# A change to a kernel

A Trainium2 kernel in Tile. Each change is traced through the code before it is run; then its result is given, and at the end why.

## The inputs

From the reference program:

~~~python
D_MODEL = 1024
BATCH = 1
SEQ = 512
DEPTH = 1
RET_HEADS = 4
RET_DK = 64
RET_DV = 128
RET_QK = RET_HEADS * RET_DK
RET_V = RET_HEADS * RET_DV
CHUNK = 128
FOX_HEADS = 8
FOX_DH = 64
FOX_W = FOX_HEADS * FOX_DH
Q_BLOCK = 128
D_FF = -(-8 * D_MODEL // (3 * 256)) * 256
ROPE_BASE = 10000.0
EPS = 1e-6
IN_SIZES = (RET_QK, RET_QK, RET_V, RET_V, FOX_W, FOX_W, FOX_W, FOX_HEADS, D_MODEL, D_MODEL)
IN_COLS = sum(IN_SIZES)
kernel_name = "hybrid_retention_fox_gated_block"
_drawn_inputs = setup_inputs
def setup_inputs(seed: int = 0) -> dict:
    key = jax.random.key(seed)
    ks = jax.random.split(key, 16)
    f32 = jnp.float32
    nrm = lambda k, shp: jax.random.normal(k, shp, f32)
    L = DEPTH
    return {
        "x": nrm(ks[0], (BATCH, SEQ, D_MODEL)),
        "g_mix": 1.0 + 0.02 * nrm(ks[1], (L, D_MODEL)),
        "w_in": nrm(ks[2], (L, D_MODEL, IN_COLS)) * D_MODEL ** -0.5,
        "b_forget": 1.0 + 0.5 * nrm(ks[3], (L, FOX_HEADS)),
        "g_ret_norm": 1.0 + 0.02 * nrm(ks[4], (L, RET_V)),
        "w_ret_o": nrm(ks[5], (L, RET_V, D_MODEL)) * RET_V ** -0.5,
        "g_fox_q": 1.0 + 0.02 * nrm(ks[6], (L, FOX_DH)),
        "g_fox_k": 1.0 + 0.02 * nrm(ks[7], (L, FOX_DH)),
        "w_fox_o": nrm(ks[8], (L, FOX_W, D_MODEL)) * FOX_W ** -0.5,
        "w_out": nrm(ks[9], (L, D_MODEL, D_MODEL)) * D_MODEL ** -0.5,
        "g_ffn": 1.0 + 0.02 * nrm(ks[10], (L, D_MODEL)),
        "w_gate": nrm(ks[11], (L, D_MODEL, D_FF)) * D_MODEL ** -0.5,
        "w_up": nrm(ks[12], (L, D_MODEL, D_FF)) * D_MODEL ** -0.5,
        "w_down": nrm(ks[13], (L, D_FF, D_MODEL)) * D_FF ** -0.5,
    }
def setup_inputs(seed=0):
    import zlib
    import numpy as np
    out = dict(_drawn_inputs(seed))
    spreads = {}
    factors = {'g_mix': 3.226, 'g_ret_norm': 8.0, 'g_fox_q': 8.0, 'g_fox_k': 8.0, 'g_ffn': 11.645}
    for name, (base, spread) in spreads.items():
        noise = np.random.default_rng([zlib.crc32(name.encode()), seed]).standard_normal(out[name].shape)
        drawn = base * np.exp(spread * noise) if base else spread * noise
        out[name] = __import__('jax').numpy.asarray(drawn.astype(out[name].dtype))
    for name, factor in factors.items():
        out[name] = (out[name] * factor).astype(out[name].dtype)
    return out
~~~

## The kernel

This version passes the check below. Parts that the changes do not touch are left out, as marked.

~~~python
from contextlib import ExitStack
import numpy as np
import concourse.bass as bass
import concourse.tile as tile
from concourse import mybir
from concourse._compat import with_exitstack
F32 = mybir.dt.float32
F32R = mybir.dt.float32r
I32 = mybir.dt.int32
BF16 = mybir.dt.bfloat16
AF = mybir.ActivationFunctionType
ALU = mybir.AluOpType
AX = mybir.AxisListType
P = 128
D = 1024
S = 512
NT = S // P
NK = D // P
RH, RDK, RDV = 4, 64, 128
FH, FD = 8, 64
DFF = 2816
NF = DFF // P
EPS = 1e-6
MM3 = 3 / 2400.0
WARM = 8 * (512,) + 3 * (128,)
NEG = -1e30
PAD_CST, PAD_FTOK, PAD_SM = 104, 104, 32
C_GMIX = 0
C_GFFN = C_GMIX + NK
C_BF = C_GFFN + NK
C_GQ = C_BF + FH
C_GK = C_GQ + 1
C_ZETA = C_GK + 1
C_GCH = C_ZETA + RH
C_EARLY = C_GCH + 2
T_ID = 0
T_TRI = T_ID + P
T_MASK = T_TRI + P
C_TAB = T_MASK + P
C_COS = 0
C_SIN = C_COS + NT * 2 * 32
C_DEC = C_SIN + NT * 2 * 32
C_GRET = C_DEC + RH * P
C_XI = C_GRET + RH * RDV
C_LATE = C_XI + 2 * P
@with_exitstack
def block_kernel(ctx: ExitStack, tc, x, xT, c_early, c_tab, c_late, w_qf, w_tok, w_vg, w_a, w_y, w_o, w_gu, w_gl, w_dn, w_dh, out):
    nc = tc.nc
    PS = bass.MemoryType.PSUM
# ... lines 50 to 52 left out
    def after(ins, prev):
        tc.add_manual_dep(ins.ins, prev.ins.name, mybir.DependencyInfo(mybir.DependencyClass.NoSync, mybir.DependencyReason.DATA), reason="order")
    def in_order(ins):
        if pinned[0]:
            if pinned[1] is not None:
                after(ins, pinned[1])
            pinned[1] = ins
    def move(to, src):
        ins = nc.sync.dma_start(out=to, in_=src)
        if moves[0]:
            if moves[1] is not None:
                after(ins, moves[1])
            moves[1] = ins
        return ins
    moves = [False, None]
    def mm(o, **kw):
        in_order(nc.tensor.matmul(o, **kw))
    def turn(o, src):
        in_order(nc.tensor.transpose(out=o, in_=src, identity=ident))
    def f32(ap):
        return ap.bitcast(F32)
    cst = tc.alloc_tile_pool(name="cst", bufs=1, side="left")
    wp = tc.alloc_tile_pool(name="wp", bufs=1, side="left")
    ftok = tc.alloc_tile_pool(name="ftok", bufs=1, side="left")
    rtok = tc.alloc_tile_pool(name="rtok", bufs=1, side="left")
    drp = tc.alloc_tile_pool(name="drp", bufs=1, space=bass.MemoryType.DRAM)
    rwk = tc.alloc_tile_pool(name="rwk", bufs=2, side="left")
    sm = ctx.enter_context(tc.tile_pool(name="sm", bufs=2, side="right"))
    hp = tc.alloc_tile_pool(name="hp", bufs=1, side="right")
    bp = tc.alloc_tile_pool(name="bp", bufs=1, side="right")
    ps = tc.alloc_tile_pool(name="ps", bufs=2, space=PS)
    def bank(tag):
        return ps.tile([P, 512], F32, name=tag, tag=tag, bufs={"acc": 4, "sc": 2, "tp": 2}[tag])
    ce = cst.tile([P, C_EARLY], F32, name="ce")
    ss1 = cst.tile([P, NT], F32, name="ss1")
    rstd1 = cst.tile([P, NT], F32, name="rstd1")
    ones = cst.tile([P, P], F32, name="ones")
    gq = cst.tile([P, 1], F32, name="gq")
    r1 = cst.tile([P, S], F32, name="r1")
    cst.tile([P, PAD_CST], F32, name="pad")
    sm.tile([P, PAD_SM], F32, name="pad", tag="pad", bufs=1)
    warm = rwk.tile([P, 512], BF16, name="warm")
    nc.vector.memset(warm, 0.0)
    cold = sm.tile([P, 2], F32, name="cold", tag="cold", bufs=1)
    nc.gpsimd.memset(cold, 0.0)
    ctab = cst.tile([P, C_TAB], F32, name="ctab")
    ident, tri, mask = (ctab[:, o:o + P] for o in (T_ID, T_TRI, T_MASK))
    def rsqrt(dst, ss, inv_n, shape, nm, pool=None, behind=None):
        v = (pool or sm).tile(shape, F32, name=nm + "v", tag=nm + "v", bufs=1 if pool else 2)
        yi = (pool or sm).tile(shape, I32, name=nm + "y", tag=nm + "y", bufs=1 if pool else 2)
        a = (pool or sm).tile(shape, F32, name=nm + "a", tag=nm + "a", bufs=1 if pool else 2)
# ... lines 104 to 116 left out
    WU, WP = 1056, 1152
    RAW, WB, SG, PT, CBUF = 2, 3, 14, 2, 2
    RF, CF, PF, SF, LAG = (5.72, 4.64, 5.6, 4.6, 11.2), (3.0, 2.0, 2.26, 4.0), 5.9, (0.63, 0.83, 1.57, 1.4), 2
    VF, TAIL = 1.8, 2.2
    raw_pools, part_pools, turns = [wp] * RAW, [wp] * WB, [0, 0]
    def next_pool(pools, n):
        pool = pools[turns[n] % len(pools)]
        turns[n] += 1
        return pool, pools.count(pool)
    def load_w(src, width=1024):
        pool, bufs = next_pool(raw_pools, 0)
        raw = pool.tile([P, WU if pool is wp else 1024], F32, name="raw", tag="raw", bufs=bufs)
        load_w.last = move(raw[:, :width], src)
        return raw
    def split_raw(raw, width=1024):
        pool, bufs = next_pool(part_pools, 1)
        h = pool.tile([P, WP if pool is wp else 1024], F32R, name="wh", tag="wh", bufs=bufs)
        l = pool.tile([P, WP if pool is wp else 1024], F32R, name="wl", tag="wl", bufs=bufs)
        split_raw.last = (nc.scalar.copy(out=h[:, :width], in_=raw[:, :width]),
                          tt(out=l[:, :width], in0=raw[:, :width], in1=f32(h)[:, :width], op=ALU.subtract))
        return h, l
    def split_w(src, width=1024):
        h, l = split_raw(begun.pop(0) if begun else load_w(src, width), width)
        if coming:
            begun.append(load_w(*coming.pop(0)))
        return h, l
    begun, coming = [], []
    def gmix(k):
        return ce[:, C_GMIX + k:C_GMIX + k + 1]
    def gffn(k):
        return ce[:, C_GFFN + k:C_GFFN + k + 1]
    def three(o, sh, sl, mh, ml, first, last):
        mm(o, lhsT=sh, rhs=mh, start=first, stop=False)
        mm(o, lhsT=sh, rhs=ml, start=False, stop=False)
        mm(o, lhsT=sl, rhs=mh, start=False, stop=last)
    def split_ps(src, h, l):
        nc.scalar.copy(out=h, in_=src)
        tt(out=l, in0=src, in1=f32(h), op=ALU.subtract)
    xh = hp.tile([P, NK, S], F32R, name="xh")
    xl = hp.tile([P, NK, S], F32R, name="xl")
    xf = [rtok.tile([P, 4, S], F32, name="xf", tag=f"rtok{i}") for i in range(2)]
    xs = [ftok.tile([P, 2, D], F32, name="xs", tag=n) for n in ("qf", "kf")]
    raws = [wp.tile([P, WU], F32, name="raw", tag="raw", bufs=RAW) for u in range(2)]
    spare = ftok.tile([P, 2, 1024], F32, name="spare", tag="vf")
    raws += [spare[:, u, :] for u in range(2)]
    first_units = [[wp.tile([P, WP], F32R, name=n, tag=n, bufs=WB) for n in ("wh", "wl")] for u in range(4)]
    for k in range(NK):
# ... lines 164 to 170 left out
        if k == 2:
            for load in loads:
                tc.add_manual_dep(load.ins, head.ins.name, mybir.DependencyInfo(mybir.DependencyClass.Sync, mybir.DependencyReason.DATA), reason="the first two pairs of tiles come alone")
# ... lines 174 to 194 left out
    blocks = [bp.tile([P, 2, 1024], F32, name=f"blk{b}") for b in range(4)]
    def load_block(b):
        for v in range(2):
            nc.sync.dma_start(out=blocks[b][:, v, :], in_=w_vg[b, v])
# ... lines 199 to 208 left out
    cl = rtok.tile([P, C_LATE], F32, name="cl")
    nc.sync.dma_start(out=cl, in_=c_late)
    nc.gpsimd.memset(ones, 1.0)
    nc.gpsimd.tensor_scalar_mul(gq, ce[:, C_GQ:C_GQ + 1], FD ** -0.5)
    gk = ce[:, C_GK:C_GK + 1]
    def broadcast_cols(r, dst, wide=None, behind=None):
        pb = bank("tp")
        if wide is not None:
            one = nc.vector.tensor_copy(out=wide, in_=r.rearrange("p (t o) -> p t o", o=1).broadcast_to([P, NT, P]))
            if behind is not None:
                after(one, behind)
        for t in range(NT):
            if wide is None:
                rb = sm.tile([P, P], F32, name="rb", tag="rb")
                ts(out=rb, in0=ones, scalar1=r[:, t:t + 1], scalar2=None, op0=ALU.mult)
            turn(pb[:, t * P:(t + 1) * P], rb if wide is None else wide[:, t, :])
        nc.scalar.copy(out=dst, in_=pb)
    def tok_group(src, evac, cuts=(512,), done=(), behind=None):
        u = 0
        for c, w in enumerate(cuts):
            accs = [bank("acc") for _ in range(NT)]
            kpu = 1024 // (w // 256 * 256)
            for k in range(NK):
                if k % kpu == 0:
                    h, l = done[u] if u < len(done) else split_w(src(u, w * kpu), w * kpu)
                    if behind is not None and u == len(done):
                        after(split_raw.last[0], behind)
                    u += 1
# ... lines 237 to 243 left out
    def run(gen):
        for _ in gen:
            pass
    class Fill:
        def __init__(self, *gens):
            self.gens, self.debt = list(gens), 0.0
        def step(self):
            while self.gens:
                c = next(self.gens[0], None)
                if c is not None:
                    return c
                self.gens.pop(0)
            return None
        def __call__(self, us):
            self.debt += us
            while self.debt > 0:
                c = self.step()
                if c is None:
                    self.debt = 0.0
                else:
                    self.debt -= c
        def until(self, left):
            while len(self.gens) > left:
                self.step()
    def evac_to(dst, func):
        def f(t, c, acc):
            act(out=dst[:, t, :], in_=acc, func=func, scale=rstd1[:, t:t + 1])
        return f
    rz = rtok.tile([P, NT, 512], F32, name="rz", tag="rz")
    def unit(group):
        return lambda u, width: w_tok[group, u]
    B12, B11, B21, B22 = blocks
    xv = [f.rearrange("p (j o) t -> p j o t", o=2) for f in xf]
    HS = S // 2
    A11, A12, A21, A22 = ((0, 0), (1, 0), (0, HS), (1, HS))
    sums = ftok.tile([P, 2, 4, HS], F32, name="sums", tag="vf")
    def x_sum(n, p, q, op, behind=None):
        for i in range(2):
            to = sums[:, n, 2 * i:2 * i + 2, :]
            p_, q_ = (to if b is None else xv[i][:, :, b[0], b[1]:b[1] + HS] for b in (p, q))
            one = tt(out=to, in0=p_, in1=q_, op=op)
            if behind is not None:
                after(one, behind)
        h = bp.tile([P, 4, HS], F32R, name="sh", tag="sh", bufs=2)
        l = bp.tile([P, 4, HS], F32R, name="sl", tag="sl", bufs=2)
        split_to_parts(sums[:, n], h, l)
        return lambda j, tp: tuple(f[:, j, tp * P:(tp + 1) * P] for f in (h, l))
    def split_to_parts(src, h, l):
        nc.scalar.copy(out=h, in_=src)
        tt(out=l, in0=src, in1=f32(h), op=ALU.subtract)
    def x_block(b):
        return lambda j, tp: tuple(f[:, 2 * j + b[0], b[1] + tp * P:b[1] + (tp + 1) * P] for f in (xh, xl))
    def halves_of(block, add=None, behind=None):
        parts = []
        for v in range(2):
            if add is not None:
                one = tt(out=block[:, v, :], in0=block[:, v, :], in1=add[:, v, :], op=ALU.add)
                if behind is not None:
                    after(one, behind)
            parts.append(split_raw(block[:, v, :]))
        return parts
    def products(os, parts, stat, new, by_bank=False):
        steps = [(j, tp) for j in range(4) for tp in range(2)]
        for j, tp in sorted(steps, key=lambda s: s[1]) if by_bank else steps:
            h, l = parts[j // 2]
            cs = slice(j % 2 * 512, j % 2 * 512 + 512)
            sh, sl = stat(j, tp)
            for n, (a, b) in enumerate(((sh, h), (sl, h), (sh, l))):
                mm(os[tp], lhsT=a, rhs=b[:, cs], start=new and j + n == 0, stop=j == 3 and n == 2, skip_group_check=not new)
    def squares(t, behind):
        junk = ftok.tile([P, D], BF16, name="junk", tag="sq", bufs=1)
        one = act(out=junk, in_=xs[t // 2][:, t % 2, :], func=AF.Square, accum_out=ss1[:, t:t + 1])
        after(one, behind)
        return one
    def add_to(block, v, other, behind=None):
        one = tt(out=block[:, v, :], in0=block[:, v, :], in1=other[:, v, :], op=ALU.add)
        if behind is not None:
            after(one, behind)
# ... lines 322 to 325 left out
    s1 = x_sum(0, A21, A22, ALU.subtract)
    sq = squares(1, squares(0, split_raw.last[0]))
    b11_low = split_raw.last[1]
    add_to(B11, 0, B12)
    add_to(B11, 1, B12, b11_low)
    t1 = [split_raw(B11[:, 0, :])]
    after(split_raw.last[0], sq)
    sq = squares(3, squares(2, split_raw.last[0]))
    t1.append(split_raw(B11[:, 1, :]))
    after(split_raw.last[0], sq)
    t1_low = split_raw.last[1]
    us = [ftok.tile([P, 4, 512], F32, name="u", tag=n) for n in ("qf", "kf")]
# ... lines 338 to 342 left out
    def queue(ins):
        after(ins, turn_of[0])
        turn_of[0] = ins
        return ins
    def half(block, v):
        parts = split_raw(block[:, v, :])
        queue(split_raw.last[1])
        return parts
    def sum_half(block, v, other):
        queue(tt(out=block[:, v, :], in0=block[:, v, :], in1=other[:, v, :], op=ALU.add))
    def x_parts(n, p, q, op):
        for i in range(2):
            to = sums[:, n, 2 * i:2 * i + 2, :]
            p_, q_ = (to if b is None else xv[i][:, :, b[0], b[1]:b[1] + HS] for b in (p, q))
            queue(tt(out=to, in0=p_, in1=q_, op=op))
    def x_low(n):
        h = bp.tile([P, 4, HS], F32R, name="sh", tag="sh", bufs=2)
        l = bp.tile([P, 4, HS], F32R, name="sl", tag="sl", bufs=2)
        nc.scalar.copy(out=h, in_=sums[:, n])
        queue(tt(out=l, in0=sums[:, n], in1=f32(h), op=ALU.subtract))
        return lambda j, tp: tuple(f[:, j, tp * P:(tp + 1) * P] for f in (h, l))
# ... lines 364 to 370 left out
        after(nc.scalar.copy(out=us[tp][:, 3, :], in_=z_[tp]), b3_cast)
# ... lines 372 to 384 left out
    x_parts(0, None, A12, ALU.add)
    t3.append(half(B12, 1))
    products(x_, t3, s3, False)
    for tp in range(2):
        nc.scalar.copy(out=us[tp][:, 2, :], in_=x_[tp])
    b6 = [half(B22, 0)]
    s4 = x_low(0)
    b6.append(half(B22, 1))
    products(z_, b6, s4, False)
    wide = ftok.tile([P, NT, P], F32, name="wide", tag="sq", bufs=1)
    vr = rtok.tile([P, NT, 512], F32, name="vr", tag="rtok0")
    gs = rtok.tile([P, NT, 512], F32, name="gs", tag="rtok1")
# ... lines 397 to 405 left out
    def act_queue(ins):
        after(ins, turn_act[0])
        turn_act[0] = ins
    def scaled(o, bank_, t):
        act_queue(act(out=o, in_=bank_, func=AF.Copy, scale=rstd1[:, t:t + 1]))
    def gate_of(t):
        act_queue(act(out=gs[:, t, :], in_=gs[:, t, :], func=AF.Silu, scale=rstd1[:, t:t + 1]))
# ... lines 413 to 426 left out
    orp = tc.alloc_tile_pool(name="orp", bufs=1, side="right")
    sgp = tc.alloc_tile_pool(name="sgp", bufs=1, side="right")
    orh = orp.tile([P, RH, S], F32R, name="orh")
    orl = orp.tile([P, RH, S], F32R, name="orl")
# ... lines 431 to 437 left out
    fox = {}
    def ret_rotate(t):
        z5 = rz[:, t, :].rearrange("p (a h s d) -> p a h s d", a=2, h=RH, s=2)
        z1, z2 = z5[:, :, :, 0, :], z5[:, :, :, 1, :]
        c = cosv[:, t].broadcast_to([P, 2, RH, 32])
        s = sinv[:, t].broadcast_to([P, 2, RH, 32])
        rot = rwk.tile([P, 512], F32, name="rot", tag="rot")
        r5 = rot.rearrange("p (a h s d) -> p a h s d", a=2, h=RH, s=2)
        ta = rwk.tile([P, 2, RH, 32], F32, name="ta", tag="ta", bufs=1)
        tb = rwk.tile([P, 2, RH, 32], F32, name="tb", tag="tb", bufs=1)
        first = gp.tensor_tensor(out=ta, in0=z1, in1=c, op=ALU.mult)
        if t == 0:
            tc.add_manual_dep(first.ins, last_low.ins.name, mybir.DependencyInfo(mybir.DependencyClass.Sync, mybir.DependencyReason.DATA), reason="GpSimd's part comes behind most of the sums")
        gp.tensor_tensor(out=tb, in0=z2, in1=s, op=ALU.mult)
        gp.tensor_tensor(out=r5[:, :, :, 0, :], in0=ta, in1=tb, op=ALU.subtract)
        td = rwk.tile([P, 2, RH, 32], F32, name="td", tag="ta", bufs=1)
        tcc = rwk.tile([P, 2, RH, 32], F32, name="tcc", tag="tb", bufs=1)
# ... lines 455 to 457 left out
        kz = rwk.tile([P, 256], F32, name="kz", tag="kz")
        last = gp.tensor_tensor(out=kz.rearrange("p (h d) -> p h d", h=RH), in0=rot[:, 256:512].rearrange("p (h d) -> p h d", h=RH),
                         in1=ce[:, C_ZETA:C_ZETA + RH].rearrange("p (h o) -> p h o", o=1).broadcast_to([P, RH, RDK]), op=ALU.mult)
        ret[t].update(rot=rot, kz=kz, rotated=last)
    def ret_turn(t):
        rot = ret[t]["rot"]
        rT = rwk.tile([P, 6, P], F32, name="rT", tag="rT")
        pt = bank("tp")
        for j in range(4):
            turn(pt[:, j * P:(j + 1) * P], rot[:, j * P:(j + 1) * P])
        nc.scalar.copy(out=rT[:, 0:4, :], in_=pt.rearrange("p (j q) -> p j q", j=4))
        tt(out=rT[:, 4:6, :], in0=rT[:, 0:2, :], in1=xiT, op=ALU.mult)
        ret[t].update(rT=rT)
    def ret_scores(t):
        rT, kz = ret[t]["rT"], ret[t]["kz"]
        sT = rwk.tile([P, 512], F32, name="sT", tag="sT")
        sps = [bank("tp") for e in range(2)]
        for e, sp in enumerate(sps):
            rows = slice(e * 64, (e + 1) * 64)
            for a in range(2):
                mm(sp[:, a * P:(a + 1) * P], lhsT=rT[rows, 2 + a, :], rhs=rT[rows, a, :], start=True, stop=True)
            tt(out=sT[:, e * 256:(e + 1) * 256], in0=sp[:, 0:256], in1=dec[:, e * 256:(e + 1) * 256], op=ALU.mult)
        ret[t].update(sT=sT)
        if t < NT - 1:
            kv = (ret[t - 1]["o"][0] if t else bank("sc"))[:, 256:512]
            for h in range(RH):
                rows = slice((h % 2) * 64, (h % 2 + 1) * 64)
                mm(kv[rows, (h // 2) * P:(h // 2 + 1) * P], lhsT=kz[:, h * RDK:(h + 1) * RDK], rhs=vr[:, t, h * P:(h + 1) * P], start=True, stop=True)
            sn = rwk.tile([P, 2, P], F32, name="sn", tag="sn")
            if t == 0:
# ... lines 488 to 493 left out
    def ret_values(t):
        rT, sT = ret[t]["rT"], ret[t]["sT"]
        o = [bank("sc") for e in range(2)]
        pairs = [(e, a, slice(a * P, (a + 1) * P)) for e in range(2) for a in range(2)]
        for e, a, os in pairs:
            h = 2 * a + e
            mm(o[e][:, os], lhsT=sT[:, (2 * e + a) * P:(2 * e + a + 1) * P], rhs=vr[:, t, h * P:(h + 1) * P], start=t == 0 or a == 0, stop=t == 0, skip_group_check=t > 0)
        if t:
            for e, a, os in pairs:
                rows = slice(e * 64, (e + 1) * 64)
                mm(o[e][:, os], lhsT=rT[rows, 4 + a, :], rhs=ret[t]["st"][rows, a, :], start=False, stop=True, skip_group_check=True)
        ret[t].update(o=o)
    def ret_norm(t):
        o = ret[t]["o"]
        o = [o[h % 2][:, (h // 2) * P:(h // 2 + 1) * P] for h in range(RH)]
        mv = sm.tile([P, RH, 2], F32, name="mv", tag="mv")
        bs = sm.tile([P, RH, 6], F32, name="bs", tag="bs")
        r4 = sm.tile([P, RH], F32, name="r4", tag="r4")
# ... lines 512 to 517 left out
        og = rwk.tile([P, 512], F32, name="og", tag="og")
# ... lines 519 to 522 left out
    def ret_out(t):
        og = ret[t]["og"]
        after(gp.tensor_tensor(out=gs[:, t, :], in0=gs[:, t, :], in1=gret, op=ALU.mult), ret[1]["rotated"])
        tt(out=og, in0=og, in1=gs[:, t, :], op=ALU.mult)
        pt = bank("tp")
        for h in range(RH):
            turn(pt[:, h * P:(h + 1) * P], og[:, h * P:(h + 1) * P])
        tq = slice(t * P, (t + 1) * P)
        split_ps(pt.rearrange("p (h q) -> p h q", h=RH), orh[:, :, tq], orl[:, :, tq])
    vf = ftok.tile([P, NT, FH * FD], F32, name="vf", tag="vf")
    qf = ftok.tile([P, NT, FH * FD], F32, name="qf", tag="qf")
    kf = ftok.tile([P, NT, FH * FD], F32, name="kf", tag="kf")
    fz = ftok.tile([P, NT, FH], F32, name="fz")
    def head_norm(z):
        s8 = sm.tile([P, NT, FH], F32, name="s8", tag="s8")
        def one(t):
            sq = ftok.tile([P, 512], F32, name="sq", tag="sq", bufs=1)
            act(out=sq, in_=z[:, t, :], func=AF.Square)
            nc.vector.tensor_reduce(out=s8[:, t, :], in_=sq.rearrange("p (h d) -> p h d", h=FH), axis=AX.X, op=ALU.add)
            if t == NT - 1:
                r8 = sm.tile([P, NT, FH], F32, name="r8", tag="r8")
                rsqrt(r8.rearrange("p t h -> p (t h)"), s8.rearrange("p t h -> p (t h)"), 1.0 / FD, [P, NT * FH], "n8")
                for u in range(NT):
                    z3 = z[:, u, :].rearrange("p (h d) -> p h d", h=FH)
                    gp.tensor_tensor(out=z3, in0=z3, in1=r8[:, u, :].rearrange("p (h o) -> p h o", o=1).broadcast_to([P, FH, FD]), op=ALU.mult)
                normed.append(z)
        return one
    normed = []
    qnorm, knorm = head_norm(qf), head_norm(kf)
    def evac_qf(t, c, acc):
        sc = rstd1[:, t:t + 1]
        act(out=qf[:, t, c * 256:c * 256 + 256], in_=acc[:, 0:256], func=AF.Copy, scale=sc)
        if c:
            fox["fz"] = stt(out=fz[:, t, :], in0=acc[:, 256:264], scalar=sc, in1=ce[:, C_BF:C_BF + FH], op0=ALU.mult, op1=ALU.add)
            qnorm(t)
    def evac_kf(t, c, acc):
        act(out=kf[:, t, :], in_=acc, func=AF.Copy, scale=rstd1[:, t:t + 1])
        knorm(t)
    def fox_bias(h):
        cb = fwk.tile([P, S], F32, name="cb", tag="cb", bufs=CBUF)
        move(cb, cd[h:h + 1, :].broadcast_to([P, S]))
        return cb
    ra, rb = slice(0, FD), slice(FD, P)
    TRI, PSQ = (0, 3, 5, 6), 2
    def turn_heads(z, ts_=range(NT)):
        if 0 in ts_:
            turn_heads.sq = rtok.tile([P, 4, 4, NT, 32], F32, name="zsq", tag="rz")
        for t in ts_:
            nc.vector.transpose(out=turn_heads.sq.rearrange("p b a t j -> p a b t j")[:, :, :, t, :], in_=z[:, t, :].rearrange("p (a b j) -> p a b j", a=4, b=4))
    def put_heads(z, sq, name):
        zd = drp.tile([4, 32, 4, 512], F32, name="zd", tag="zd" + name)
        zt = z.rearrange("p t f -> p (t f)").rearrange("p (u c j) -> p u c j", c=4, j=32)
        for c in range(4):
            put = nc.sync.dma_start(out=zd[:, :, c, :].rearrange("b j x -> j b x"), in_=sq[32 * c:32 * c + 32].rearrange("p b a t j -> p b (a t j)"))
            after(put, load_w.last)
        for c in range(4):
            nc.sync.dma_start(out=zt[:, :, c, :], in_=zd[:, :, c, :].rearrange("b j (u i) -> (b j) u i", i=32))
    def turn_q():
        if normed and "rotated" in ret[NT - 1]:
            if "q" not in fox:
                turn_heads(qf)
            elif fox["q"] == 2:
                put_heads(qf, turn_heads.sq, "q")
            fox["q"] = fox.get("q", 0) + 1
    def fox_prep(a, e, part):
        r, o = ((ra, rb), (rb, ra))[e]
        z, g = ((kf, gk), (qf, gq))[part]
        zr, gr = z[r, a, :], g[r]
        h = fwk.tile([P, S], F32R, name=("tk", "tq")[part], tag=f"{('tk', 'tq')[part]}{e}", bufs=1)
        act(out=h[r], in_=zr, func=AF.Copy, scale=gr)
        to = h[o] if part else kls[e][r]
        stt(out=to, in0=zr, scalar=gr, in1=f32(h)[r], op0=ALU.mult, op1=ALU.subtract)
        fox[("k", "q")[part], e] = h
    def fox_twice(e):
        r, o = ((ra, rb), (rb, ra))[e]
        move(f32(fox["k", e])[o], f32(fox["k", e])[r])
    def fox_scores(a, e, i):
        tq, tk, kl = fox["q", e], fox["k", e], kls[e]
        if i == NT - 1:
            fox["cb"] = fox["bias"].pop(0)
            if e == 0:
                fox["rs", a] = sm.tile([P, 2, NT], F32, name="rs", tag="rs", bufs=2)
        cb = fox["cb"]
        n = (i + 1) * P
        m = max(n, 256)
        qs = slice(i * P, n)
        gp.tensor_tensor(out=cb[:, qs], in0=cb[:, qs], in1=mask, op=ALU.add)
        sc = bank(("sc", "tp")[i % 2])
        mm(sc[:, :m], lhsT=tq[:, qs], rhs=tk[:, :m], start=True, stop=False)
        mm(sc[:, :m], lhsT=tq[:, qs], rhs=kl[:, :m], start=False, stop=True)
        pr = fwk.tile([P, n], F32, name="pr", tag=f"pr{i}", bufs=1)
        nm = sm.tile([P, 1], F32, name="nm", tag="nm", bufs=4)
        nc.vector.tensor_tensor_reduce(out=pr[:, :n], in0=cb[:, :n], in1=sc[:, :n], scale=-1.0, scalar=3e38,
                                       op0=ALU.add, op1=ALU.min, accum_out=nm)
        fox["last"] = act(out=pr[:, :n], in_=pr[:, :n], func=AF.Exp, scale=-1.0, bias=nm, accum_out=fox["rs", a][:, e, i:i + 1])
        fox["pr", a, e, i] = pr
    def fox_turn(a, e, i):
        if i == NT - 1:
            fox["sq"] = fwk.tile([P, 4, 10, 32], F32, name="psq", tag="psq", bufs=PSQ)
        pr, to = fox["pr", a, e, i], fox["sq"].rearrange("p b c j -> p c b j")
        squares_ = pr.rearrange("p (k b j) -> p k b j", b=4, j=32)
        for k0, k1, step in ((0, min(i, 1), 3), (2, i, 1)):
            if k1 >= k0:
                c = TRI[k0] + i
                nc.vector.transpose(out=to[:, c:c + (k1 - k0) * step + 1:step], in_=squares_[:, k0:k1 + 1])
    def fox_put(a, e):
        pd = fox["pd"] = drp.tile([4, 32, 4, 320], F32, name="pd", tag=f"pd{e}")
        move(pd.rearrange("g m b x -> (g m) (b x)"), fox["sq"].rearrange("p b c j -> p (b c j)"))
        if e:
            ri = sm.tile([P, 2, NT], F32, name="ri", tag="ri", bufs=2)
            nc.vector.reciprocal(out=ri, in_=fox["rs", a])
            rd = fox["rd"] = drp.tile([2, NT, P], F32, name="rd", tag="rd")
            move(rd.rearrange("e i p -> p e i"), ri)
    def fox_get(a, e):
        pT = fox["pT", a, e] = fwk.tile([P, 4, 320], F32, name="pT", tag="pT", bufs=PT)
        for b in range(4):
            move(pT[32 * b:32 * b + 32], fox["pd"][:, :, b, :].rearrange("g m x -> m g x"))
        if e:
            rw = fox["rw", a] = fwk.tile([P, S], F32, name="rw", tag="rw", bufs=1)
            for h, rows in enumerate((ra, rb)):
                move(rw[rows], fox["rd"][h:h + 1].rearrange("o i p -> o (i p)").broadcast_to([FD, S]))
    def fox_values(a):
        av = bank("sc")
        o = av.rearrange("p (g i j) -> p g i j", g=4, i=NT)
        for k in range(NT):
            c = TRI[k] + k
            for e in range(2):
                mm(o[e * FD:(e + 1) * FD, :, k:, :].rearrange("p g i j -> p g (i j)"), lhsT=vf[:, k, (2 * a + e) * FD:(2 * a + e + 1) * FD],
                   rhs=fox["pT", a, e][:, :, 32 * c:32 * (c + NT - k)], start=k == 0, stop=k == NT - 1)
        o = o.rearrange("p g i j -> p i g j")
        tt(out=o, in0=o, in1=fox["rw", a].rearrange("p (i g j) -> p i g j", i=NT, g=4), op=ALU.mult)
        h, l = (f[:, a, :].rearrange("p (i g j) -> p i g j", i=NT, g=4) for f in (ofh, ofl))
        split_ps(o, h, l)
    def feat(src, nu, mh, ml, evac):
        accs = [bank("acc") for _ in range(2)]
        for k in range(4 * nu):
            if k % 4 == 0:
                h, l = split_w(src(k // 4))
            for m2 in range(2):
                fs = slice(k % 4 * 256 + m2 * P, k % 4 * 256 + m2 * P + P)
                three(accs[m2], h[:, fs], l[:, fs], mh[:, k, :], ml[:, k, :], k == 0, k == 4 * nu - 1)
                if k == 4 * nu - 1:
                    evac(m2, accs[m2])
                yield S * MM3
    sig = {}
    def gates(mp, which=(0, 1)):
        for g in which:
            def evac(m2, acc):
                sg = sgp.tile([P, S], F32, name="sg", tag="sg", bufs=SG)
                tt(out=sg, in0=acc, in1=r1, op=ALU.mult)
                sig[g, 2 * mp + m2] = sg
            yield from feat(lambda u: w_a[g, mp, u], 2, xh, xl, evac)
    def y_ret(mp):
        def evac(m2, acc):
            s0 = sig[0, 2 * mp + m2]
            after(act(out=s0, in_=s0, func=AF.Sigmoid), fox["last"])
            tt(out=s0, in0=acc, in1=s0, op=ALU.mult)
        yield from feat(lambda u: w_y[0, mp], 1, orh, orl, evac)
# ... lines 681 to 718 left out
    fa = ftok.tile([P, NT * FH], F32, name="fa")
    lf = ftok.tile([P, NT, FH], F32, name="lf")
    lff = lf.rearrange("p t h -> p (t h)")
    stt(out=fa, in0=fzf, scalar=-1.0, in1=fzf, op0=ALU.mult, op1=ALU.max)
    act(out=fa, in_=fa, func=AF.Exp, scale=-1.0)
    act(out=fa, in_=fa, func=AF.Ln, bias=1.0)
    stt(out=lff, in0=fzf, scalar=0.0, in1=fa, op0=ALU.min, op1=ALU.subtract)
    lp = ftok.tile([P, NT - 1, FH], F32, name="lp")
# ... lines 727 to 730 left out
    cps = bank("tp")
    mm(cps[:, :NT * FH], lhsT=tri, rhs=lff, start=True, stop=False)
    mm(cps[:, FH:NT * FH], lhsT=ones, rhs=lp.rearrange("p t h -> p (t h)"), start=False, stop=True)
    cs = ftok.tile([P, NT, FH], F32, name="cs")
    ftok.tile([P, PAD_FTOK], F32, name="pad")
    nc.vector.tensor_copy(out=cs, in_=cps[:, 0:NT * FH].rearrange("p (t h) -> p t h", t=NT))
    put_heads(kf, turn_heads.sq, "k")
    rwk.release()
    rtok.release()
    fill(CF[1])
    pc = bank("tp")
    for t in range(NT):
        turn(pc[0:FH, t * P:(t + 1) * P], cs[:, t, :])
    cT = ftok.tile([FH, S], F32, name="cT", tag="sq", bufs=1)
    nc.vector.tensor_scalar_mul(cT, pc[0:FH, :], -1.0)
    cd = drp.tile([FH, S], F32, name="cd")
    nc.sync.dma_start(out=cd, in_=cT)
    fwk = tc.alloc_tile_pool(name="fwk", bufs=2, side="left")
    ofp = tc.alloc_tile_pool(name="ofp", bufs=1, side="right")
    kls = [fwk.tile([P, S], F32R, name="kl", tag=f"kl{e}", bufs=1) for e in range(2)]
# ... lines 751 to 753 left out
    moves[0] = True
    fox["bias"] = [fox_bias(0)]
    for part in range(2):
        fox_prep(0, 0, part)
    fill(CF[3])
    fox_twice(0)
    fox["bias"].append(fox_bias(1))
    fill(PF)
    ofh = ofp.tile([P, 4, S], F32R, name="ofh")
    ofl = ofp.tile([P, 4, S], F32R, name="ofl")
    chain = [(a, e, i) for a in range(4) for e in range(2) for i in reversed(range(NT))]
    for s in range(len(chain) + 6):
        a, n = s // 8, s % 8
        if n < 2 and a < 4:
            fox_prep(a, 1, n)
        if n in (4, 5) and a < 3:
            fox_prep(a + 1, 0, n - 4)
        if n == 2 and a < 4:
            fox_twice(1)
        if n == 6 and a < 3:
            fox_twice(0)
        if s < len(chain):
            fox_scores(*chain[s])
            if n in (1, 5) and 2 * a + n // 4 + 2 < FH:
                fox["bias"].append(fox_bias(2 * a + n // 4 + 2))
        if n == 5 and a:
# ... lines 780 to 783 left out
        if n == 6 or n == 2 and a:
            fox_put(*chain[s - 6 + 3][:2])
        if n == 7 or n == 3 and a:
            fox_get(*chain[s - 7 + 3][:2])
        if LAG <= s < len(chain) + LAG:
            fox_turn(*chain[s - LAG])
        fill(SF[chain[s][2]] if s < len(chain) else TAIL)
    moves[0] = False
    pinned[0] = False
    fwk.release()
    ftok.release()
    mgp = tc.alloc_tile_pool(name="mgp", bufs=1, side="left")
    mgh = mgp.tile([P, NK, S], F32R, name="mgh")
    mgl = mgp.tile([P, NK, S], F32R, name="mgl")
    fill.until(0)
    for mp in range(4):
        if mp == 3:
            run(gates(mp, (1,)))
        ys = []
        run(feat(lambda u: w_y[1, mp], 1, ofh, ofl, lambda m2, acc: ys.append(acc)))
        for m2 in range(2):
            m = 2 * mp + m2
# ... lines 806 to 815 left out
    HT = S // 2
    xp = tc.alloc_tile_pool(name="xp", bufs=1, side="right")
    x1 = xp.tile([P, NK, S], F32, name="x1")
    xfh = [xp.tile([P, 7, HT], F32R, name="xfh", tag=f"xfh{j}") for j in range(4)]
    xfl = [xp.tile([P, 7, HT], F32R, name="xfl", tag=f"xfl{j}") for j in range(4)]
    s4 = xp.tile([P, 4, HT], F32, name="s4", tag="s4")
    wq = tc.alloc_tile_pool(name="wq", bufs=1, side="right")
    tmp = tc.alloc_tile_pool(name="tmp", bufs=1, side="left")
# ... lines 824 to 828 left out
    def split_x(j, at, f):
        cast = nc.scalar.copy(out=xfh[j][:, at, :], in_=f)
        tt(out=xfl[j][:, at, :], in0=f, in1=f32(xfh[j])[:, at, :], op=ALU.subtract)
        return cast
    def x_sums(j):
        fx = tmp.tile([P, 7, HT], F32, name="fx", tag="fx")
        for m2 in range(2):
            act(out=fx[:, 2 * m2:2 * m2 + 2, :], in_=x1[:, 2 * j + m2, :].rearrange("p (s t) -> p s t", s=2), func=AF.Copy, scale=gffn(2 * j + m2))
        tt(out=fx[:, S1, :], in0=fx[:, A21, :], in1=fx[:, A22, :], op=ALU.subtract)
        tt(out=fx[:, S2, :], in0=fx[:, S1, :], in1=fx[:, A11, :], op=ALU.subtract)
        tt(out=fx[:, S3, :], in0=fx[:, A11, :], in1=fx[:, A21, :], op=ALU.subtract)
        tt(out=s4[:, j, :], in0=fx[:, S2, :], in1=fx[:, A12, :], op=ALU.add)
        split_x(j, slice(S1, S3 + 1), fx[:, S1:S3 + 1, :])
    for mp in range(4):
        def evac_o(m2, acc):
# ... lines 844 to 851 left out
            else:
                sq2 = tmp.tile([P, S], F32, name="sq2", tag="sq2")
                act(out=sq2, in_=xn, func=AF.Square)
                gp.tensor_tensor(out=sqs, in0=sqs, in1=sq2, op=ALU.add)
        for n, _ in enumerate(feat(lambda u: w_o[mp, u], 2, mgh, mgl, evac_o)):
            if n == 8 and mp:
                x_sums(mp - 1)
    B12, B11, B21, B22 = range(4)
    GROUPS = [512] * 5 + [256]
    ring, fq = [0], None
    def pair_tile(pool, dt, name, tag):
        return pool.tile([P, 2, 1024], dt, name=name, tag=tag)
    def load_group(g, which):
        w = GROUPS[g]
        for b in which:
            block = pair_tile(fq if b == B21 and g % 2 else wq, F32, f"b{b}", "b2f" if b == B21 and g % 2 else f"b{b}")
            raws[g][b] = [block[:, v, :2 * w] for v in range(2)]
            for v in range(2):
                nc.sync.dma_start(out=raws[g][b][v], in_=w_gu[g, b, v] if w == 512 else w_gl[b, v])
    def ring_parts():
        i = ring[0] % 3
        ring[0] += 1
        hl = pair_tile(fq if i == 2 else wq, F32R, "ps", f"r{i}")
        return [hl[:, v, :] for v in range(2)]
    def part(raw, pinned_=True):
        w2 = raw.shape[-1]
        h, l = (f[:, :w2] for f in ring_parts())
        part.cast = nc.scalar.copy(out=h, in_=raw)
        low = tt(out=l, in0=raw, in1=f32(h), op=ALU.subtract)
        if pinned_:
            queue(low)
        else:
            turn_of[0] = low
        return h, l
    def sum_of(g, b, c, v):
        queue(tt(out=raws[g][b][v], in0=raws[g][b][v], in1=raws[g][c][v], op=ALU.add))
        return raws[g][b][v]
    def sums_in_parts(g, b, c):
        return [part(f) for f in [sum_of(g, b, c, v) for v in range(2)]]
    def gu(os, parts, slot, new, w, by=1):
        steps = [(j, tp) for j in range(4) for tp in range(2)]
        for j, tp in sorted(steps, key=lambda s: (s[0] // by, s[1], s[0])):
            h, l = parts[j // 2]
            cs = slice(j % 2 * w, j % 2 * w + w)
            sh, sl = (f[j][:, slot, tp * P:(tp + 1) * P] for f in (xfh, xfl))
            for n, (a, b) in enumerate(((sh, h), (sl, h), (sh, l))):
                mm(os[tp][:, :w], lhsT=a, rhs=b[:, cs], start=new and j + n == 0, stop=j == 3 and n == 2, skip_group_check=not new)
    HALF = 8
    parts_of = {}
    def h_tile(k):
        return pf[:, :, k, :]
    def prepare(k):
# ... lines 904 to 913 left out
        if n % 4 == 2:
            prepare.hl = wq.tile([P, 4, S], F32R, name="hl", tag="b2")
        hl = (xp.tile([P, 2, S], F32R, name="hl", tag="s4") if n % 4 == 0 else fq.tile([P, 2, S], F32R, name="hl", tag="b2f") if n % 4 == 1
# ... lines 917 to 923 left out
    def p_sums(j):
        fx = wq.tile([P, 4, HT], F32, name="fx", tag="b1")
        a11, a21, a12, a22 = (pf[:, s2, 2 * j + m2, :] for m2 in range(2) for s2 in range(2))
        after(tt(out=fx[:, 0, :], in0=a21, in1=a22, op=ALU.subtract), prepare.low)
        tt(out=fx[:, 1, :], in0=fx[:, 0, :], in1=a11, op=ALU.subtract)
        tt(out=fx[:, 2, :], in0=a11, in1=a21, op=ALU.subtract)
        tt(out=fx[:, 3, :], in0=fx[:, 1, :], in1=a12, op=ALU.add)
        after(split_x(j, A11, a11), prepare.last)
        split_x(j, slice(A12, A22 + 1), h_tile(2 * j + 1))
        split_x(j, slice(S1, S3 + 1), fx[:, 0:3, :])
        split_x(j, S4, fx[:, 3, :])
# ... lines 935 to 943 left out
    fq = tc.alloc_tile_pool(name="fq", bufs=1, side="left")
    fq.tile([P, 64], F32, name="pad")
# ... lines 946 to 949 left out
    def put_h(g, cs):
        for c in cs:
            pb = bank("tp")
            for t in range(NT):
                turn(pb[:, t * P:(t + 1) * P], hs[g][t][:, c * P:(c + 1) * P])
            nc.scalar.copy(out=h_tile(4 * g + c), in_=pb.rearrange("p (s t) -> p s t", s=2))
    SQUARES = range(5)
    def turn_squares(g, t, pinned_=True):
        to = squares[g, t // 2].rearrange("p b c t j -> p c b t j")[:, :, :, t % 2, :]
        turned = nc.vector.transpose(out=to, in_=hs[g][t].rearrange("p (c b j) -> p c b j", c=4, b=4))
        return queue(turned) if pinned_ else turned
    def place_of_squares(g, half):
        squares[g, half] = xp.tile([P, 4, 4, 2, 32], F32, name="squares", tag="s4")
    def put_squares(g, half, which=range(16)):
        for i in which:
            a, b = i // 4, i % 4
            to = pf[32 * b:32 * b + 32, half, 4 * g:4 * g + 4, :].rearrange("p c (t a j) -> p (c t) a j", t=2, a=4)
            nc.sync.dma_start(out=to[:, :, a, :], in_=squares[g, half][32 * a:32 * a + 32, b].rearrange("p c t j -> p (c t) j"))
    squares = {}
    us_all = [fq.tile([P, 4, 512], F32, name=f"us{tp}", tag=f"us{tp}") for tp in range(2)]
    pinned[0] = True
    for g, w in enumerate(GROUPS):
        def u_(tp, slot):
            if w == 512:
                return us_all[tp][:, slot, :]
            return us_all[tp][:, 1 + slot // 2 * 2, slot % 2 * w:slot % 2 * w + w]
        x_, z_, y_ = [bank("acc") for _ in range(2)], [bank("acc") for _ in range(2)], [bank("sc") for _ in range(2)]
        def keep(slot, os, behind=None):
            for tp in range(2):
                copy = nc.scalar.copy(out=u_(tp, slot), in_=os[tp][:, :w])
                if behind:
                    after(copy, behind)
        if g == 0:
# ... lines 983 to 988 left out
            fp = tc.alloc_tile_pool(name="fp", bufs=1, side="left")
            pf = fp.tile([P, 2, NF, HT], F32, name="pf")
        else:
# ... lines 992 to 999 left out
            keep(0, x_, part.cast)
        if g + 1 < len(GROUPS):
            load_group(g + 1, (B21,))
        gu(z_, parts, S1, True, w)
# ... lines 1004 to 1014 left out
        def gate_0():
            for tp in range(2):
                queue(tt(out=u_(tp, 0), in0=y_[tp][:, :w], in1=u_(tp, 0), op=ALU.add))
                act(out=u_(tp, 0), in_=u_(tp, 0), func=AF.Silu, scale=rstd2[:, tp:tp + 1])
# ... lines 1019 to 1073 left out
    def whole(k, ms):
        h, l, ph, pl = parts_of[k]
        for m in ms:
            fs = slice(m * P, (m + 1) * P)
            three(accs[m], h[:, fs], l[:, fs], ph, pl, k == HALF, k == NF - 1)
            if k == NF - 1:
                tt(out=x1[:, m, :], in0=accs[m], in1=x1[:, m, :], op=ALU.add)
# ... lines 1081 to 1086 left out
    for k in range(HALF + 2, NF):
        prepare(k)
        if k - HALF - 2 in (0, 2):
            half = (k - HALF - 2) // 2
            name = ("xfh", "xfl")[half]
            squares[SQUARES[-1], half] = xp.tile([P, 7, HT], F32, name="squares", tag=name + "3")[:, 0:4, :].rearrange("p b (c t j) -> p b c t j", c=4, t=2)
            for t in range(2):
                after(turn_squares(SQUARES[-1], 2 * half + t, False), prepare.low)
        if k - HALF - 2 in (0, 4):
# ... lines 1096 to 1098 left out
            (xfh, xfl)[half][3] = xp.tile([P, 7, HT], F32R, name=name, tag=name + "3")
# ... lines 1100 to 1102 left out
    WT = {"raw": (4, F32, (fq, "us0"), (wq, "b3")), "ah": (3, F32R, (wq, "b1"), (fq, "b2f")), "al": (3, F32R, (fq, "r2"), (wq, "r1")), "t": (4, F32, (wq, "b0")),
          "c0": (4, F32R, (wq, "r0")), "c1": (4, F32R, (wq, "b2"))}
    seen = {}
    def wtile(name):
        n, dt, *places = WT[name]
        i = seen.get(name, 0)
        seen[name] = i + 1
        pool, tag = places[i % len(places)]
        return pool.tile([P, n, 512], dt, name=name, tag=tag)
    def split_to(src, tags):
        if len(tags) == 1:
            hl = wtile(tags[0])
            h, l = hl[:, 0:2, :], hl[:, 2:4, :]
        else:
            h, l = wtile(tags[0]), wtile(tags[1])
        split_to.last = nc.scalar.copy(out=h, in_=src), tt(out=l, in0=src, in1=f32(h), op=ALU.subtract)
        return h, l
# ... lines 1120 to 1134 left out
    def product(o, w, slot, new, js=range(4)):
        (h, l), i = w
        for j in js:
            fs = slice(j * P, (j + 1) * P)
            for n, (st, mv) in enumerate(((h, xfh), (h, xfl), (l, xfh))):
                first = new and j == 0 and n == 0
                mm(o, lhsT=st[:, i, fs], rhs=mv[j][:, slot, :], start=first, stop=j == 3 and n == 2, skip_group_check=not new)
# ... lines 1142 to 1159 left out
    def quarters(q, y, z, u):
        tt(out=q[:, 0, :], in0=y, in1=u[:, 0, :], op=ALU.add)
        tt(out=q[:, 2, :], in0=z, in1=u[:, 1, :], op=ALU.subtract)
        tt(out=q[:, 3, :], in0=u[:, 3, :], in1=u[:, 2, :], op=ALU.subtract)
    u2 = fq.tile([P, 2, 4, HT], F32, name="u2", tag="us1")
    def u_tile():
        turns_u[0] += 1
        return u2[:, turns_u[0] % 2]
# ... lines 1168 to 1173 left out
        rows = [out[m * P:(m + 1) * P, :] for m in (2 * g, 2 * g + 1)]
# ... lines 1175 to 1183 left out
        def put(i):
            nc.sync.dma_start(out=rows[i // 2][:, i % 2 * HT:i % 2 * HT + HT], in_=o[:, i, :])
        product(x, w["B11"], A11, True)
        product(z, w["T1"], S1, True)
        after(put_x, tt(out=u[:, 0, :], in0=x, in1=xq[:, 0, :], op=ALU.add))
# ... lines 1189 to 1211 left out
def _constants():
# ... lines 1213 to 1219 left out
    def rope(a):
        a = a.astype(f).reshape(NT, P, half).transpose(1, 0, 2)
        return np.stack([a, a * f(RDK ** -0.5)], 2).reshape(P, NT * 2 * half)
    diff = idx[None, :] - idx[:, None]
    dec = [np.where(diff >= 0, ex(np.maximum(diff, 0) * lg[h]), 0).astype(f) for h in range(RH)]
    xi = np.stack([np.concatenate([np.tile(ex((idx + f(1)) * lg[2 * a + e]), (RDK, 1)) for e in range(2)]) for a in range(2)], 1).reshape(P, 2 * P)
# ... lines 1226 to 1234 left out
_CONST = _constants()
_OUTS = [((D, S), "float32")]
def _layout(i):
    a = {k: np.asarray(v) for k, v in i.items()}
    f = np.float32
    early = np.concatenate([
        a["g_mix"][0].reshape(NK, P).T, a["g_ffn"][0].reshape(NK, P).T,
        np.broadcast_to(a["b_forget"][0], (P, FH)),
        np.tile(a["g_fox_q"][0], 2)[:, None], np.tile(a["g_fox_k"][0], 2)[:, None], _CONST["zeta"], _CONST["gch"]], 1)
# ... lines 1244 to 1246 left out
    def tok(m):
        return m.reshape(4, 2, P, m.shape[1]).transpose(0, 2, 1, 3).reshape(4, P, -1)
    def fm(m):
        k, n = m.shape
        return m.reshape(k // 512, 4, P, n // 256, 256).transpose(3, 0, 2, 1, 4).reshape(n // 256, k // 512, P, 1024)
    def halves(m):
        k, n = m.shape
        v = m.reshape(k // 256, 2, P, n // 256, 2, P)
        v = np.stack([v[:, 0, :, :, 1], v[:, 0, :, :, 0], v[:, 1, :, :, 0], v[:, 1, :, :, 1]])
        return v.transpose(3, 2, 0, 1, 4).reshape(n // 256, P, 4, k // 2)
    def pair_blocks(a0, a1):
        v = np.stack([m.reshape(2, 2, 2, P, -1)[:, :, o] for o, m in ((0, a1), (0, a0), (1, a0), (1, a1))])
        return v.transpose(0, 1, 3, 2, 4).reshape(4, 2, P, -1)
# ... lines 1260 to 1280 left out
def kernel(**inputs):
# ... lines 1282 to 1285 left out
    for name, v in _layout(inputs).items():
        arrays[f"in_{name}_dram"] = v
        args.append(nc.dram_tensor(f"in_{name}_dram", v.shape, mybir.dt.from_np(v.dtype), kind="ExternalInput").ap())
    for i, (shape, dtype) in enumerate(_OUTS):
        args.append(nc.dram_tensor(f"out_{i}_dram", shape, mybir.dt.from_np(np.dtype(dtype)), kind="ExternalOutput").ap())
# ... lines 1291 to 1295 left out
~~~

## The check

Each version is built for the chip and then run in the instruction-level simulator with its race detector on. The run must end, and the outputs must be finite and agree with the reference within bounds. A version can fail by a data race, a semaphore race, a deadlock, NaN or inf, wrong values, a read of memory that it has not written, or a refusal by the build. The simulator fills memory that was never written with NaN and refuses most reads of bytes that still belong to an earlier tile. Tile gives a tile its slot at its first write; tiles of one tag take their slots in the order in which the code first writes them, while other ready work may be reordered; a deadlock over slots is found when the kernel is built. The race detector takes semaphore waits and drains, with what follows from them, as order. Queue order serves between TensorE's matmuls and transposes, except in the row-tile case below; on another engine it does not order a compute instruction's write after an earlier compute instruction's read, whatever the distance. It also counts as data races, when nothing orders them, two engines on one PSUM bank and 32-partition quadrant, reads included; two matmuls from different row tiles of one tiling mode into one bank and quadrant; and two Pool instructions in which different Q7 cores both read or both write the same 16 partitions, the cores being counted from each operand's start partition. A wait on an engine's compute instruction covers its earlier compute instructions. Most reads of SBUF or PSUM bytes last written under another tensor's name are refused, padding included.

## Change 1, to the kernel above

~~~diff
--- before.py
+++ after.py
@@ -115,7 +115,7 @@
     for n in WARM:
         mm(bank("tp")[:, :n], lhsT=warm[:, 0:P], rhs=warm[:, :n], start=True, stop=True)
     WU, WP = 1056, 1152
-    RAW, WB, SG, PT, CBUF = 2, 3, 14, 2, 2
+    RAW, WB, SG, PT, CBUF = 2, 3, 14, 2, 3
     RF, CF, PF, SF, LAG = (5.72, 4.64, 5.6, 4.6, 11.2), (3.0, 2.0, 2.26, 4.0), 5.9, (0.63, 0.83, 1.57, 1.4), 2
     VF, TAIL = 1.8, 2.2
     raw_pools, part_pools, turns = [wp] * RAW, [wp] * WB, [0, 0]
@@ -618,29 +618,29 @@
         fox["pr", a, e, i] = pr
     def fox_turn(a, e, i):
         if i == NT - 1:
-            fox["sq"] = fwk.tile([P, 4, 10, 32], F32, name="psq", tag="psq", bufs=PSQ)
-        pr, to = fox["pr", a, e, i], fox["sq"].rearrange("p b c j -> p c b j")
+            fox["sq", a, e] = fwk.tile([P, 4, 10, 32], F32, name="psq", tag="psq", bufs=PSQ)
+        pr, to = fox["pr", a, e, i], fox["sq", a, e].rearrange("p b c j -> p c b j")
         squares_ = pr.rearrange("p (k b j) -> p k b j", b=4, j=32)
         for k0, k1, step in ((0, min(i, 1), 3), (2, i, 1)):
             if k1 >= k0:
                 c = TRI[k0] + i
                 nc.vector.transpose(out=to[:, c:c + (k1 - k0) * step + 1:step], in_=squares_[:, k0:k1 + 1])
     def fox_put(a, e):
-        pd = fox["pd"] = drp.tile([4, 32, 4, 320], F32, name="pd", tag=f"pd{e}")
-        move(pd.rearrange("g m b x -> (g m) (b x)"), fox["sq"].rearrange("p b c j -> p (b c j)"))
+        pd = fox["pd", e] = drp.tile([4, 32, 4, 320], F32, name="pd", tag=f"pd{e}")
+        move(pd.rearrange("g m b x -> (g m) (b x)"), fox["sq", a, e].rearrange("p b c j -> p (b c j)"))
         if e:
             ri = sm.tile([P, 2, NT], F32, name="ri", tag="ri", bufs=2)
             nc.vector.reciprocal(out=ri, in_=fox["rs", a])
-            rd = fox["rd"] = drp.tile([2, NT, P], F32, name="rd", tag="rd")
+            rd = fox["rd", e] = drp.tile([2, NT, P], F32, name="rd", tag="rd")
             move(rd.rearrange("e i p -> p e i"), ri)
     def fox_get(a, e):
         pT = fox["pT", a, e] = fwk.tile([P, 4, 320], F32, name="pT", tag="pT", bufs=PT)
         for b in range(4):
-            move(pT[32 * b:32 * b + 32], fox["pd"][:, :, b, :].rearrange("g m x -> m g x"))
+            move(pT[32 * b:32 * b + 32], fox["pd", e][:, :, b, :].rearrange("g m x -> m g x"))
         if e:
             rw = fox["rw", a] = fwk.tile([P, S], F32, name="rw", tag="rw", bufs=1)
             for h, rows in enumerate((ra, rb)):
-                move(rw[rows], fox["rd"][h:h + 1].rearrange("o i p -> o (i p)").broadcast_to([FD, S]))
+                move(rw[rows], fox["rd", e][h:h + 1].rearrange("o i p -> o (i p)").broadcast_to([FD, S]))
     def fox_values(a):
         av = bank("sc")
         o = av.rearrange("p (g i j) -> p g i j", g=4, i=NT)
@@ -762,29 +762,29 @@
     ofh = ofp.tile([P, 4, S], F32R, name="ofh")
     ofl = ofp.tile([P, 4, S], F32R, name="ofl")
     chain = [(a, e, i) for a in range(4) for e in range(2) for i in reversed(range(NT))]
-    for s in range(len(chain) + 6):
+    for s in range(len(chain) + 8):
         a, n = s // 8, s % 8
         if n < 2 and a < 4:
             fox_prep(a, 1, n)
         if n in (4, 5) and a < 3:
             fox_prep(a + 1, 0, n - 4)
-        if n == 2 and a < 4:
-            fox_twice(1)
-        if n == 6 and a < 3:
-            fox_twice(0)
         if s < len(chain):
             fox_scores(*chain[s])
-            if n in (1, 5) and 2 * a + n // 4 + 2 < FH:
-                fox["bias"].append(fox_bias(2 * a + n // 4 + 2))
-        if n == 5 and a:
+        if n == 1 and a < 4:
+            fox_twice(1)
+        if n == 5 and a < 3:
+            fox_twice(0)
+        if n in (1, 5) and 2 * a + n // 4 + 2 < FH:
+            fox["bias"].append(fox_bias(2 * a + n // 4 + 2))
+        if n == 7 and a:
             fill(VF)
             if a == 1:
                 fill.until(8)
             fox_values(a - 1)
-        if n == 6 or n == 2 and a:
-            fox_put(*chain[s - 6 + 3][:2])
-        if n == 7 or n == 3 and a:
-            fox_get(*chain[s - 7 + 3][:2])
+        if n == 7 and a < 4 or n == 3 and a:
+            fox_put(*chain[s - 7 + 3][:2])
+        if n in (1, 5) and a:
+            fox_get(*chain[s - 9 + 3][:2])
         if LAG <= s < len(chain) + LAG:
             fox_turn(*chain[s - LAG])
         fill(SF[chain[s][2]] if s < len(chain) else TAIL)
~~~

### Trace

1. The diff, hunk by hunk.
 - `CBUF` goes from 2 to 3: tag `cb` in `fwk` gains one `[P, 512]` F32 slot, 2048 B per partition.
 - `fox["sq"]`, `fox["pd"]` and `fox["rd"]` get keys `(a, e)`, `e` and `e`. Tags `psq`, `pd0`, `pd1`, `rd` keep their counts.
 - The loop runs to `len(chain) + 8`, so s = 0..39.
 - `fox_twice` moves from n = 2, 6 before the scores to n = 1, 5 behind them. `fox_bias` leaves the `s < len(chain)` block.
 - `fox_values` moves from n = 5 to n = 7, `fox_put` from 6/2 to 7/3, and `fox_get` from 7/3 to 1/5 of the next group.

2. Indices. Number the heads m = 2a + e, so `chain[s]` belongs to m = s // 4. Put uses `chain[s - 4]`: s = 7 gives `chain[3]` (0,0), s = 11 gives `chain[7]` (0,1), s = 31 gives `chain[27]` (3,0), s = 35 gives `chain[31]` (3,1). At s = 39, a = 4 blocks the first clause. At s = 3, a = 0 blocks the second. Get uses `chain[s - 6]`: s = 9 gives `chain[3]`, s = 13 gives `chain[7]`, s = 37 gives `chain[31]`. Each head gets one put and one get. Values run at s = 15, 23, 31, 39 for a = 0..3, all inside the longer range.

3. Does the put read the right, complete `psq`? `fox_turn(*chain[s - LAG])` with LAG 2 writes head 0 at s = 2..5 and head m at 4m+2..4m+5. The put is at 4m+7. Head m+1's tile is already taken at 4m+6, so the old single name would have pointed at it; `fox["sq", a, e]` keeps the older tile. PSQ = 2: head m+2 takes its slot at 4m+10, behind the put at 4m+7. Columns: i = 3 writes c = 3 and 6..9 through the step-3 and step-1 pieces, as before. Complete and live.

4. DRAM tiles. Head 0: `fox["pd", 0]` is written at s = 7 and read at s = 9. Head 1's put at s = 11 writes tag `pd1`, read at 13. Head 2's put makes a new tile of tag `pd0` at s = 15, behind the read at 9. `rd` is written at 11 and read at 13, the next tile of its tag written at 19. Both accesses are on tiles, so Tile puts the completion wait between the put and the get; the Trainium skill's DMA page says queue order alone would not serve, and nothing here relies on it.

5. `pT` with PT = 2: head 0 at s = 9, head 1 at 13, values(0) at 15, head 2 at 17, head 3 at 21. The middle trip a = 2 has gets at 25 and 29, values at 31, then 33. A third tile is never wanted before values frees one. `rw`, one slot: get 13, values 15, get 21. Could values read `rw` unset? `fox["rw", a]` is made at 8a+13, values run at 8a+15. Closed by those numbers.

6. `fox_twice(1)` now runs at s = 8a+1. `fox_prep(a, 1, 0)` at 8a made `fox["k", 1]` and wrote rows `r`; the DMA fills rows `o`. The first reader is the score at 8a+4. The `tk1` slot's earlier tile was last read at 8a-1. `fox_twice(0)` at 8a+5 follows prep at 8a+4; scores (a,0) ended at 8a+3 and (a+1,0) begin at 8a+8. Could the preceding score call at n = 1 use the half-filled tile? It is e = 0, reading `fox["k", 0]`. At n = 5 the call is e = 1. No overlap. `kls` and `tq` writes are untouched.

7. Biases. Heads 0 and 1 are loaded before the loop. At s = 4m+1 head m+2 loads, while m is in use and m+1 waits: three live, three slots. Head 3 loads at s = 5, behind head 0's last use at 3. The last load is head 7 at s = 21; at s = 25, 6+0+2 = 8 fails, and a = 4 fails too. The pops at s = 4m stay in order.

8. Can the chain over `move` deadlock? The chain follows code order. Each move's waits go to instructions traced earlier: twice on prep, bias on the `cd` store and on the scores of the head three before, put on turns and on the reciprocal, get on its put and on values(a-1), `load_w` on earlier splits. Other single slots: `pr{i}` written at s, turned at s+2, rewritten at s+4. `rs` bufs 2: a is read by the put at 8a+11, a+2 is allocated at 8a+16. `ri` likewise has two. Every slot is released by code in front of its next request, so no cycle.

9. `fill.until(8)` moves from s = 13 to 15 but still stands directly before the first `fox_values`, so `vf` is as complete as before. The filler list is in left-out lines. `sg` slots are freed only after the loop either way, so timing does not alter their count. `fox["last"]` exists from s = 0, and edges go backwards.

10. PSUM. Values take `bank("sc")` after the n = 7 score, i = 0, also `sc`: two slots, the older with its reader already traced. Output columns are e*64, contraction is all 128 rows, so no pair of row tiles is made. DVE multiplies in place, then ScalarE copies, under tile dependencies. Closed.

11. Space in the fox phase, in bytes. Left: `cst` 128+32+32+512+32+2048+416+1536 = 4736. `wp` 2×4224 + 6×4608 = 36096. `ftok` 24576 + 2048 + 4×128 + 96 + 416 = 27648. `fwk`: kl 4096, tk/tq 8192, cb 6144, pr 5120, psq 10240, pT 10240, rw 2048 = 46080. Sum 114560. Right: `hp` 32768, `orp` 16384, `sgp` 28672, `ofp` 16384 = 94208. `sm` visible, with `rb` counted: about 3424, rsqrt names partly left out. Total about 212192 against about 208 KiB. Is a margin of about 600 B enough? `rb` (1024 B) is taken only where `wide` is None, and a `wide` tile is made for the printed broadcast, so the slack is probably nearer 1.6 KB. Hidden small `sm` tiles of 32 B a slot would fit. The exact sum cannot be formed: lines of `rsqrt` and `ret_norm` are left out.

12. Release: `fwk.release()` follows s = 39, so values(3) and its `rw` and `pT` reads are traced before. `ofh` and `ofl` for a = 3 are complete before the first `w_y[1, mp]` product.

13. Weighing. No ordering, slot or naming fault was found. The riskiest new access is the put at 4m+7 reading `psq` after the next head took its own tile; the key `fox["sq", a, e]` with PSQ = 2 closes it. The remaining risk is the 2048 B growth against a thin margin, which by the visible sum fits. The forecast is a pass, with a refusal for space as the alternative.

Verdict before the run: it passes the check (chance of passing: 84 in 100).

### Result

The version passed the check.

## Why change 1 passed

A near version read memory that it had not written, or went out of bounds:

~~~text
RuntimeError: Attempt to read data for sbuf tensor psq_1961 (id: 279) accessed memory that's potentially conflicting with
  - warm_92 (line 94, id: 12)
  - zsq_1659 (line 569, id: 224)
~~~

From that version to this one:

~~~diff
--- before.py
+++ after.py
@@ -619,6 +619,6 @@
     def fox_turn(a, e, i):
         if i == NT - 1:
-            fox["sq"] = fwk.tile([P, 4, 10, 32], F32, name="psq", tag="psq", bufs=PSQ)
-        pr, to = fox["pr", a, e, i], fox["sq"].rearrange("p b c j -> p c b j")
+            fox["sq", a, e] = fwk.tile([P, 4, 10, 32], F32, name="psq", tag="psq", bufs=PSQ)
+        pr, to = fox["pr", a, e, i], fox["sq", a, e].rearrange("p b c j -> p c b j")
         squares_ = pr.rearrange("p (k b j) -> p k b j", b=4, j=32)
         for k0, k1, step in ((0, min(i, 1), 3), (2, i, 1)):
@@ -627,19 +627,19 @@
                 nc.vector.transpose(out=to[:, c:c + (k1 - k0) * step + 1:step], in_=squares_[:, k0:k1 + 1])
     def fox_put(a, e):
-        pd = fox["pd"] = drp.tile([4, 32, 4, 320], F32, name="pd", tag=f"pd{e}")
-        move(pd.rearrange("g m b x -> (g m) (b x)"), fox["sq"].rearrange("p b c j -> p (b c j)"))
+        pd = fox["pd", e] = drp.tile([4, 32, 4, 320], F32, name="pd", tag=f"pd{e}")
+        move(pd.rearrange("g m b x -> (g m) (b x)"), fox["sq", a, e].rearrange("p b c j -> p (b c j)"))
         if e:
             ri = sm.tile([P, 2, NT], F32, name="ri", tag="ri", bufs=2)
             nc.vector.reciprocal(out=ri, in_=fox["rs", a])
-            rd = fox["rd"] = drp.tile([2, NT, P], F32, name="rd", tag="rd")
+            rd = fox["rd", e] = drp.tile([2, NT, P], F32, name="rd", tag="rd")
             move(rd.rearrange("e i p -> p e i"), ri)
     def fox_get(a, e):
         pT = fox["pT", a, e] = fwk.tile([P, 4, 320], F32, name="pT", tag="pT", bufs=PT)
         for b in range(4):
-            move(pT[32 * b:32 * b + 32], fox["pd"][:, :, b, :].rearrange("g m x -> m g x"))
+            move(pT[32 * b:32 * b + 32], fox["pd", e][:, :, b, :].rearrange("g m x -> m g x"))
         if e:
             rw = fox["rw", a] = fwk.tile([P, S], F32, name="rw", tag="rw", bufs=1)
             for h, rows in enumerate((ra, rb)):
-                move(rw[rows], fox["rd"][h:h + 1].rearrange("o i p -> o (i p)").broadcast_to([FD, S]))
+                move(rw[rows], fox["rd", e][h:h + 1].rearrange("o i p -> o (i p)").broadcast_to([FD, S]))
     def fox_values(a):
         av = bank("sc")
~~~

The likeliest place to break was the put. It now runs at s = 4m+7, while `fox_turn` takes the next head's `psq` at s = 4m+6.

In the near version both used the single name `fox["sq"]`. At s = 6 `fox_turn` had rebound the name to head 1's tile, and at s = 7 the put for head 0 stood before that pass's `fox_turn`. So only i = 3 had been turned into the tile that the put read: columns 3, 6, 8 and 9 of ten. The other six still held bytes of earlier pools, which is what the message reports: a read of `psq_1961` conflicting with `warm_92` (from `rwk`) and `zsq_1659` (from `rtok`). That head 0's put is the refused read is likely; the message names the tensor, not the pass.

`fox["sq", a, e]` in both functions makes the put read the tile that head m filled at 4m+2 to 4m+5. `PSQ` = 2 keeps it until head m+2 asks at 4m+10. The rule, that most reads of bytes last written under another tensor's name are refused, comes from the check and the message.

The `pd` and `rd` keys prevent nothing here: head 0's put is at 7, its get at 9, the next put at 11. In the kernel before the change, the put at n = 6 or 2 stood before `fox_turn` of the same pass, so the single name was still right.

On a chip. No chip run of this version is shown, and a pass in the simulator leaves that open.

The trace in hindsight. Step 3 decided it: it saw the next tile taken at 4m+6 and the keyed name closing it.

Step 3 has one false detail, "i = 3 writes c = 3 and 6..9": the slices give 3, 6, 8 and 9, since column 7 comes from i = 2. All ten columns are still filled by i = 0, so the conclusion holds.

The sums of step 11 recount to 208768 plus about 3424, against about 208 KiB; the `sm` part rested on left-out lines, and the build's acceptance settles that it fits. Step 9's "`sg` slots are freed only after the loop either way" rested on left-out filler lines; the pass settles only that no deadlock or refusal came of it.

To carry over. When a consumer is moved later in a software pipeline and finds its tile through a shared dictionary name, check in which pass the producer rebinds that name, and then that the tag has a slot for each tile alive at once.
